# A change to a kernel

A Trainium2 kernel in raw Bass. Each change is traced through the code before it is run; then its result is given, and at the end why.

## The inputs

From the reference program:

~~~python
D_MODEL = 1024
BATCH = 1
SEQ = 512
DEPTH = 1
HEAD_DIM = 64
MOBA_HEADS = D_MODEL // (2 * HEAD_DIM)
DIFF_HEADS = D_MODEL // (4 * HEAD_DIM)
MOBA_WIDTH = MOBA_HEADS * HEAD_DIM
DIFF_QK_WIDTH = DIFF_HEADS * 2 * HEAD_DIM
DIFF_V_DIM = 2 * HEAD_DIM
DIFF_WIDTH = DIFF_HEADS * DIFF_V_DIM
MIX_WIDTH = MOBA_WIDTH + DIFF_WIDTH
IN_PROJ_WIDTH = 3 * MOBA_WIDTH + 2 * DIFF_QK_WIDTH + DIFF_WIDTH
MOBA_BLOCK = 256
MOBA_TOPK = 3
MOBA_QCHUNK = 32
DENSE_QBLOCK = 128
FFN_HIDDEN = ((8 * D_MODEL + 3 * 256 - 1) // (3 * 256)) * 256
ROPE_THETA = 10000.0
RMS_EPS = 1e-6
kernel_name = "hymba_moba_diffattn_swiglu"
_drawn_inputs = setup_inputs
def setup_inputs(seed: int = 0) -> dict:
    key = jax.random.key(seed)
    ks = jax.random.split(key, 17)
    f32 = jnp.float32
    def nrm(k, shape, scale):
        return jax.random.normal(k, shape, f32) * scale
    def gain(k, shape):
        return 1.0 + 0.02 * jax.random.normal(k, shape, f32)
    L = DEPTH
    return {
        "x": jax.random.normal(ks[0], (BATCH, SEQ, D_MODEL), f32),
        "attn_norm": gain(ks[1], (L, D_MODEL)),
        "w_in": nrm(ks[2], (L, D_MODEL, IN_PROJ_WIDTH), D_MODEL ** -0.5),
        "moba_q_norm": gain(ks[3], (L, HEAD_DIM)),
        "moba_k_norm": gain(ks[4], (L, HEAD_DIM)),
        "diff_q_norm": gain(ks[5], (L, HEAD_DIM)),
        "diff_k_norm": gain(ks[6], (L, HEAD_DIM)),
        "lambda_q1": nrm(ks[7], (L, HEAD_DIM), 0.1),
        "lambda_k1": nrm(ks[8], (L, HEAD_DIM), 0.1),
        "lambda_q2": nrm(ks[9], (L, HEAD_DIM), 0.1),
        "lambda_k2": nrm(ks[10], (L, HEAD_DIM), 0.1),
        "diff_subln": gain(ks[11], (L, DIFF_V_DIM)),
        "w_out": nrm(ks[12], (L, MIX_WIDTH, D_MODEL), MIX_WIDTH ** -0.5),
        "ffn_norm": gain(ks[13], (L, D_MODEL)),
        "w_gate": nrm(ks[14], (L, D_MODEL, FFN_HIDDEN), D_MODEL ** -0.5),
        "w_up": nrm(ks[15], (L, D_MODEL, FFN_HIDDEN), D_MODEL ** -0.5),
        "w_down": nrm(ks[16], (L, FFN_HIDDEN, D_MODEL), FFN_HIDDEN ** -0.5),
    }
def setup_inputs(seed=0):
    import zlib
    import numpy as np
    out = dict(_drawn_inputs(seed))
    spreads = {}
    factors = {'attn_norm': 2.757,
     'moba_q_norm': 8.0,
     'moba_k_norm': 8.0,
     'diff_q_norm': 4.857,
     'diff_k_norm': 4.754,
     'lambda_k1': 2.926,
     'lambda_q2': 7.528,
     'lambda_k2': 8.0,
     'diff_subln': 4.741,
     'ffn_norm': 4.152}
    for name, (base, spread) in spreads.items():
        noise = np.random.default_rng([zlib.crc32(name.encode()), seed]).standard_normal(out[name].shape)
        drawn = base * np.exp(spread * noise) if base else spread * noise
        out[name] = __import__('jax').numpy.asarray(drawn.astype(out[name].dtype))
    for name, factor in factors.items():
        out[name] = (out[name] * factor).astype(out[name].dtype)
    return out
~~~

## The kernel

This version passes the check below. Parts that the changes do not touch are left out, as marked.

~~~python
from contextlib import ExitStack
import concourse.bass as bass
from concourse import mybir
ALU = mybir.AluOpType
ACT = mybir.ActivationFunctionType
AX = mybir.AxisListType
F32 = mybir.dt.float32
F32R = mybir.dt.float32r
U32 = mybir.dt.uint32
P = 128
SEQ = 512
D = 1024
FFN = 2816
HEAD = 64
EPS = 1e-6
BLOCK = 256
TT = SEQ // P
KT = D // P
PAIRS = 8
MOBA_PAIRS = 4
FT = FFN // P
LAMBDA_INIT = 0.8 - 0.6 * 1.0
Q_GAIN, K_GAIN = KT, KT + PAIRS
RSQRT_OPS = 9
# ... lines 25 to 30 stand in the diff
def score_at(qt):
    return 2 * P if qt == 0 else 0
OUT_BANKS = ((0, 1, 7, 2), (4, 5, 6, 3))
G_OUT = 3 * PAIRS
G_FFN = G_OUT + KT
# ... lines 36 to 38 left out
HALF = SEQ // 2
KTH = KT // 2
SLOTS = 4
assert FT % 2 == 0
assert SEQ // BLOCK == 2, "MoBA is causal attention for two blocks only"
# ... lines 44 to 54 left out
PLACE = {q: n for n, q in enumerate(ORDER)}
PRODUCTS = len(ORDER)
AGAIN = SLOTS
FIRST = ((4, 0, 0), (4, 1, 1), (5, 0, 2), (5, 1, 3), (2, 0, 0), (2, 1, 1), (3, 0, 2), (3, 1, 3))
# ... lines 59 to 74 left out
def build(nc, x, wt, vec, gain2, lams, ident_in, mask_in, cos_in, sin_in, out):
    with ExitStack() as ctx:
        cursor = [16512]
        def place(name, shape, dt, at=None):
            n = 4
            for s in shape[1:]:
                n *= s
            if at is None:
                at = cursor[0]
                cursor[0] += n
            return nc.alloc_sbuf_tensor_at(name, shape, dt, offset=at), at
        def sem(name):
            return ctx.enter_context(nc.semaphore(name))
        X, _ = place("residual", [P, TT, D], F32)
        RAW, _ = place("w_raw", [P, 4, D], F32)
        WH, at_wh = place("w_hi", [P, 4, D], F32R)
        WL, at_wl = place("w_lo", [P, 4, D], F32R)
        ident, _ = place("ident", [P, P], F32)
        mask, _ = place("mask", [P, P], F32)
        cosT, at_cos = place("cos", [P, SEQ], F32)
        sinT, _ = place("sin", [P, SEQ], F32)
        small, _ = place("small", [P, 256], F32)
        QG, at_tmp = place("q_gained", [P, SEQ], F32)
        QR, _ = place("q_rotated", [P, SEQ], F32)
        QS, _ = place("q_roped", [P, SEQ], F32)
        KG, _ = place("k_gained", [P, SEQ], F32)
        KR, _ = place("k_rotated", [P, SEQ], F32)
        KS, _ = place("k_roped", [P, SEQ], F32)
        VT, _ = place("v_by_dim", [P, SEQ], F32)
        C1, _ = place("q1_kept", [P, SEQ], F32, at_tmp)
        V3, _ = place("q167_kept", [P, SEQ], F32, at_tmp + 2048)
        V2A, _ = place("q16_kept_0", [P, SEQ], F32, at_tmp + 2 * 2048)
        G0, _ = place("gate_first", [P, SEQ], F32, at_tmp + 3 * 2048)
        T1, _ = place("w_sum_1", [P, D], F32, at_tmp + 4 * 2048)
        U1, _ = place("up_second", [P, SEQ], F32, at_tmp + 6 * 2048)
        WO, _ = place("w_out_parts", [P, 2, D], F32R, at_tmp)
        KB = 1024
# ... lines 112 to 114 left out
        SC, _ = place("h2_sum_parts", [P, 5, 2, KTH, HALF], F32R, r0 + SHIFT)
        LATE = [place(f"down_raw_{n}", [P, D], F32, r0 + (4 * n if n < 5 else 34) * KB)[0] for n in range(6)]
        SN, _ = place("hidden_sums", [P, UNITS, HALF], F32, r0 + 22 * KB)
        RAW1, _ = place("w_raw_odd", [P, 4, D], F32, r0 + 40 * KB + SHIFT)
        G1, _ = place("gate_second", [P, SEQ], F32, r0 + 56 * KB + SHIFT)
        U0, _ = place("up_first", [P, SEQ], F32, r0 + 58 * KB + SHIFT)
        V2B, _ = place("q16_kept_1", [P, SEQ], F32, r0 + 60 * KB + SHIFT)
        HID, _ = place("hidden", [P, FT, SEQ], F32, r0 + 62 * KB + SHIFT)
        A1, _ = place("h2_first_parts", [P, 2, KT, HALF], F32R, r0 + 106 * KB + SHIFT)
        AR, _ = place("hidden_parts", [P, SLOTS, 2, SEQ], F32R, r0 + 106 * KB + 512)
        T2, _ = place("w_sum_2", [P, D], F32, at_cos)
        V2 = (V2A, V2B)
        r2 = r1 + 32 * KB
        VF, _ = place("v_turned", [P, TT, P], F32, r2)
        QF, _ = place("q_ready", [P, SEQ], F32, r2 + 8 * KB)
# ... lines 130 to 136 stand in the diff
        HN2, _ = place("h2_normed", [P, TT, D], F32, r2)
        JUNK2, _ = place("squares2", [P, D], F32, r2 + 16 * KB)
        G2, _ = place("ffn_gain", [P, D], F32, r2 + 20 * KB)
        r3 = r2 + 24 * KB
        H2R, _ = place("h2_by_dim", [P, KT, SEQ], F32, r3)
        SR, _ = place("h2_sums", [P, 4, KTH, HALF], F32, r2 + 2 * KB + SHIFT)
        PT, _ = place("probsT", [P, 2, TT, SEQ], F32, r3)
        JUNK, _ = place("squares", [P, 2, D], F32, r3 + 16 * KB)
        PR0, _ = place("probs_0", [P, 2, SEQ], F32, at_wh + 3 * 4 * D)
        PR1, _ = place("probs_1", [P, 2, SEQ], F32, at_wl + 3 * 4 * D)
        PR = (PR0, PR1)
        VEC = small[:, 0:28]
        IND = small[:, 26:28]
        NA = small[:, 32:48]
        NY = small[:, 64:80]
        NZ = small[:, 80:96]
        RQ = small[:, 96:104]
        SUM = small[:, 104:112]
        RS = small[:, 112:120]
        MX = small[:, 120:128]
        NB = small[:, 128:136]
        SS = small[:, 136:140]
        SO = small[:, 140:144]
# ... lines 160 to 164 left out
        EX = small[:, 160:176]
        EO = small[:, 176:180]
        XR = small[:, 180:184]
        ps = ctx.enter_context(nc.psum_tensor("ps", [P, 8, SEQ], F32))
# ... lines 169 to 196 left out
        qk_newton = sem("qk_newton_step")
        o_newton = sem("o_newton_step")
        h2_newton = sem("h2_newton_step")
        ex_ready = sem("eps_scaled")
# ... lines 201 to 219 left out
        msr_s = sem("mean_square_rows")
        msr_ev = sem("mean_square_rows_evacuated")
        rq_s = sem("q_scale_ready")
        kbc_s = sem("k_rstd_spread_ready")
# ... lines 224 to 236 left out
        pt_ev = sem("probsT_ready")
# ... lines 238 to 241 left out
        mh_s, ml_s = sem("mixed_hi_ready"), sem("mixed_lo_ready")
# ... lines 243 to 255 left out
        def from_(t, n):
            return not isinstance(t, int) or t >= n
        def turned(t, qt, a, moba):
            if moba:
                return t * 8 + (2 * qt + a + 1)
# ... lines 261 to 266 stand in the diff
            return (RAW, RAW1)[u % 2][:, ROLES.index(role)]
        def unit_raw_wait(engine, u, role):
            n = ROLES.index(role)
            if u % 2:
                engine.wait_ge(raw1_in[n], 16 * (u // 2 + 1))
# ... lines 272 to 296 left out
        def hidden_source(q, c):
# ... lines 298 to 300 left out
            rows, tokens = {"P1": (0, 0), "P2": (1, 0), "P7": (0, 1), "P4": (1, 1)}[q]
# ... lines 302 to 320 left out
        def _(sp):
# ... lines 322 to 325 left out
            def rotate(dst, src, evac, pool, done, p):
# ... lines 327 to 329 left out
                for b in range(4):
                    sp.dma_start(dst[32 * b:32 * b + 32], src[32 * (b ^ 1):32 * (b ^ 1) + 32]).then_inc(done, 16)
# ... lines 332 to 383 left out
            for u in range(UNITS):
                for role in ROLES:
                    unit_load(u, role)
                if u == 0:
                    sp.wait_ge(o_turn, PAIRS - MOBA_PAIRS)
# ... lines 389 to 392 left out
            for n, (tt, half, added) in enumerate(((0, 0, 1), (1, 0, 1), (0, 1, 2), (1, 1, 2), (2, 1, 3), (3, 1, 3),
                                                   (2, 0, 4), (3, 0, 5))):
                sp.wait_ge(y_add, added)
                sp.dma_start(out[tt, :, half * SEQ:(half + 1) * SEQ],
                             X[:, tt, half * SEQ:(half + 1) * SEQ]).then_inc(stored, 16)
# ... lines 398 to 415 left out
        def _(act):
            def split_hi(slot, loads):
                act.wait_ge(raw_in[slot], loads * 16)
                nc.scalar.activation(WH[:, slot], RAW[:, slot], ACT.Copy).then_inc(w_hi, 1)
# ... lines 420 to 423 left out
            def out_hi(g):
                if g == RING3:
# ... lines 426 to 428 left out
                    nc.scalar.activation(WO[:, 0], RAW[:, 3], ACT.Copy).then_inc(w_hi, 1)
                else:
# ... lines 431 to 433 left out
                    nc.scalar.activation(H1[:, k:k + 2, 0], RAW[:, g % 4].rearrange("p (k n) -> p k n", k=2),
                                         ACT.Copy).then_inc(w_hi, 1)
            def product_hi(n):
# ... lines 437 to 447 left out
                nc.scalar.activation(WH[:, n % SLOTS], product_source(n), ACT.Copy).then_inc(c_hi, 1)
            def evacuate(p, j, bank, SQ, G, ev, col, evs, o_used):
                act.wait_ge(w_used, p * 3 + (j + 1))
                if from_(p, 1):
                    act.wait_ge(ms_s, p)
                if o_used:
                    act.wait_ge(o_sq, p - (MOBA_PAIRS + 1))
                nc.scalar.activation(SQ[:], ps[:, bank], ACT.Square).then_inc(ev, 1)
                if from_(p, 1):
                    act.wait_ge(evs, p * 3)
                nc.scalar.activation(G[:], ps[:, bank], ACT.Copy, scale=VEC[:, bass.ds(p + col, 1)]).then_inc(ev, 1)
            def q_evac(p, o_used):
                evacuate(p, 0, 0, SQQ, QG, q_ev, Q_GAIN, q_step, o_used)
            def k_evac(p, o_used):
                evacuate(p, 1, 1, SQK, KG, k_ev, K_GAIN, k_step, o_used)
            def v_evac(p):
                act.wait_ge(w_used, p * 3 + 3)
                if from_(p, 1):
                    act.wait_ge(v_turn, p)
                nc.scalar.activation(VT[:], ps[:, 0], ACT.Copy).then_inc(v_ev, 1)
            def mean_square_copy(p):
# ... lines 469 to 476 stand in the diff
                    W = (qt + 1) * P
                    at = score_at(qt)
                    for a in range(2):
                        i = 2 * qt + a
                        if qt >= 2:
                            act.wait_ge(pt_s, turned(t, qt - 2, a, moba))
                        elif from_(t, 1):
                            moba_before = t - 1 < MOBA_PAIRS if isinstance(t, int) else moba
                            act.wait_ge(pt_s, turned(t - 1, qt + 2, a, moba_before))
                        nc.scalar.activation(PR[qt % 2][:, a, 0:W], ps[:, 2 + a, at:at + W], ACT.Exp,
                                             bias=NB[:, i:i + 1], scale=RQ[:, i:i + 1],
                                             accum_out=SUM[:, i:i + 1]).then_inc(ex_s, 1)
            def pt_copy(t, qt, moba):
                for a in maps(moba):
                    act.wait_ge(pt_s, turned(t, max(qt, 1) if moba else qt, a, moba))
                    if from_(t, 1):
                        act.wait_ge(pv_s, t)
                    bank, at = 4 + (a if moba else qt % 2), turned_at(qt, moba)
                    nc.scalar.activation(PT[:, a, 0:qt + 1, qt * P:(qt + 1) * P],
                                         ps[:, bank, at:at + (qt + 1) * P].rearrange("p (k q) -> p k q", q=P),
                                         ACT.Copy).then_inc(pt_ev, 1)
            def o_squares(t):
                act.wait_ge(pv_s, t + 1)
                act.wait_ge(ms_s, min(t + 2, PAIRS) if isinstance(t, int) else t + 2)
                for qt in range(TT):
                    qs = slice(qt * P, (qt + 1) * P)
                    ins = nc.scalar.activation(SQQ[:, qs], ps[:, 6, qs], ACT.Square, accum_out=SO[:, qt:qt + 1])
                ins.then_inc(o_sq, 1)
            def mix_hi(t, moba):
                if moba:
                    act.wait_ge(pv_s, t + 1)
                    nc.scalar.activation(MIX[:, t, 0], ps[:, 6], ACT.Copy).then_inc(mh_s, 1)
                else:
                    act.wait_ge(o_turn, t - (MOBA_PAIRS - 1))
                    nc.scalar.activation(MIX[:, t, 0], ps[:, 6], ACT.Copy, scale=SUBG).then_inc(mh_s, 1)
# ... lines 512 to 516 left out
            act.dma_start(ident[:], ident_in).then_inc(ident_in_s, 16)
# ... lines 518 to 522 left out
            for k in range(KT):
                act.wait_ge(x_turned, k + 1)
                nc.scalar.activation(H1[:, k, 0], ps[:, k], ACT.Copy, scale=VEC[:, k:k + 1]).then_inc(hh, 1)
# ... lines 526 to 551 left out
            with act.Fori(1, MOBA_PAIRS) as t:
# ... lines 553 to 566 left out
                mix_hi(t, True)
# ... lines 568 to 581 left out
            with act.Fori(MOBA_PAIRS + 1, PAIRS - 1) as t:
                project_hi(t + 1, 2)
                exps(t, 0, False)
                o_squares(t - 1)
                exps(t, 1, False)
                pt_copy(t, 0, False)
                pt_copy(t, 1, False)
                q_evac(t + 1, True)
                project_hi(t + 1, 3)
                pt_copy(t, 2, False)
                exps(t, 2, False)
                mix_hi(t - 1, False)
                k_evac(t + 1, True)
                pt_copy(t, 3, False)
                project_hi(t + 1, 4)
                mean_square_copy(t + 1)
                v_evac(t + 1)
            project_hi(8, 2)
            exps(7, 0, False)
            o_squares(6)
# ... lines 602 to 607 left out
            mix_hi(6, False)
# ... lines 609 to 613 left out
            mix_hi(PAIRS - 1, False)
            for n in range(SLOTS):
                product_hi(n)
            def h2_raw(tt):
                act.wait_ge(h2_turned, tt + 1)
                nc.scalar.activation(H2R[:, :, tt * P:(tt + 1) * P],
                                     ps[:, 0:2].rearrange("p b (k q) -> p (b k) q", q=P),
                                     ACT.Copy).then_inc(h2r_s, 1)
            def first_hi(tt):
                act.wait_ge(h2r_s, tt + 1)
                qs = slice(tt * P, (tt + 1) * P)
                nc.scalar.activation(A1[:, 0, :, qs], H2R[:, :, qs], ACT.Copy).then_inc(a1_hi, 1)
            def second_hi(tt):
                act.wait_ge(h2r_s, tt + 1)
                qs, qr = slice((tt - 2) * P, (tt - 1) * P), slice(tt * P, (tt + 1) * P)
                nc.scalar.activation(SC[:, 3:5, 0, :, qs], H2R[:, :, qr].rearrange("p (b k) q -> p b k q", b=2),
                                     ACT.Copy).then_inc(a2_hi, 1)
            def sum_hi(i, source, ready, n):
                act.wait_ge(ready, n)
                nc.scalar.activation(SC[:, i, 0], source, ACT.Copy).then_inc(sc_hi, 1)
            def keep_q1(u):
# ... lines 635 to 637 left out
                nc.scalar.activation(C1[:], ps[:, bank("Q1", u)], ACT.Copy).then_inc(c1_s, 1)
            def keep_q16(u):
# ... lines 640 to 642 left out
                nc.scalar.activation(V2[u % 2][:], ps[:, bank("Q6", u)], ACT.Copy).then_inc(v2_s, 1)
            def keep_q167(u):
# ... lines 645 to 647 left out
                nc.scalar.activation(V3[:], ps[:, bank("Q7", u)], ACT.Copy).then_inc(v3_s, 1)
# ... lines 649 to 658 left out
            def down_hi(s):
# ... lines 660 to 667 left out
                nc.scalar.activation(WH[:, n % SLOTS, 0:chunk_pairs(c) * SEQ], down_source(q, c),
                                     ACT.Copy).then_inc(c_hi, 1)
            def hidden_hi(s):
# ... lines 671 to 686 left out
                nc.scalar.activation(hidden_part(s, 0), hidden_source(q, c), ACT.Copy).then_inc(ah_s, 1)
# ... lines 688 to 734 left out
        def _(dve):
            def step(ins, chain, n):
                ins.then_inc(chain, 1)
                dve.wait_ge(chain, n)
            def rsqrt(src, n, scale, chain, turn, eps=None):
                a, y, z = (v[:, 0:n] for v in (NA, NY, NZ))
                at = turn * RSQRT_OPS
# ... lines 742 to 751 stand in the diff
                step(nc.vector.tensor_tensor(z, y, y, ALU.mult), chain, at + 3)
                step(nc.vector.scalar_tensor_tensor(out=z, in0=z, scalar=-0.5 * CUBIC, in1=a, op0=ALU.mult,
                                                    op1=ALU.mult), chain, at + 4)
                step(nc.vector.scalar_tensor_tensor(out=y, in0=z, scalar=1.5 * CUBIC, in1=y, op0=ALU.add,
                                                    op1=ALU.mult), chain, at + 5)
                step(nc.vector.scalar_tensor_tensor(out=z, in0=y, scalar=1.0 / CUBIC ** 2, in1=y, op0=ALU.mult,
                                                    op1=ALU.mult), chain, at + 6)
                step(nc.vector.tensor_tensor(z, z, a, ALU.mult), chain, at + 7)
                step(nc.vector.scalar_tensor_tensor(out=z, in0=z, scalar=-10.0 / 3.0, in1=z, op0=ALU.add,
                                                    op1=ALU.mult), chain, at + 8)
                step(nc.vector.scalar_tensor_tensor(out=y, in0=z, scalar=5.0, in1=y, op0=ALU.add, op1=ALU.mult),
                     chain, at + 9)
                return y
# ... lines 765 to 777 left out
                                            H1[:, k:k + 2, 0].bitcast(F32), ALU.subtract).then_inc(w_lo, 1)
            def product_lo(n):
                dve.wait_ge(c_hi, n + 1)
                nc.vector.tensor_tensor(WL[:, n % SLOTS], product_source(n), WH[:, n % SLOTS].bitcast(F32),
                                        ALU.subtract).then_inc(c_lo, 1)
# ... lines 783 to 798 stand in the diff
                nc.vector.tensor_tensor(S[:], G[:], cosT[:], ALU.mult).then_inc(step, 1)
            def rope_sin(p, R, S, ready, rot, step):
                dve.wait_ge(rot, p * 64 + 64)
                nc.vector.tensor_tensor(R[:], R[:], sinT[:], ALU.mult).then_inc(step, 1)
                dve.wait_ge(step, p * 3 + 2)
                nc.vector.tensor_tensor(ready[:], S[:], R[:], ALU.add).then_inc(step, 1)
            def q_rope(p):
                if from_(p, 1):
# ... lines 807 to 813 left out
            def v_scale(t):
                dve.wait_ge(v_turn, t + 1)
                if from_(t, 1):
# ... lines 817 to 819 left out
                nc.vector.tensor_tensor(VF[:], ps[:, 7].rearrange("p (t d) -> p t d", t=TT),
                                        XR.unsqueeze(2).broadcast_to([P, TT, P]), ALU.mult).then_inc(vf_s, 1)
            def k_norm(p):
# ... lines 823 to 826 left out
                nc.vector.tensor_tensor(KF[:], KS[:], ps[:, 7], ALU.mult).then_inc(kn_s, 1)
            def maxima(t, v):
# ... lines 829 to 831 left out
                at = P if v == 0 else first * P
# ... lines 833 to 838 left out
                for qt in VISITS[v]:
                    s0 = score_at(qt)
                    ins = nc.vector.tensor_reduce(MX[:, 2 * qt:2 * qt + 2], ps[:, 2:4, s0:s0 + (qt + 1) * P], AX.X,
                                                  ALU.max)
                ins.then_inc(mx_s, 1)
                dve.wait_ge(mx_s, n)
                dve.wait_ge(rq_s, t + 1)
                nc.vector.scalar_tensor_tensor(out=NB[:, i], in0=MX[:, i], scalar=-1.0, in1=RQ[:, i], op0=ALU.mult,
                                               op1=ALU.mult).then_inc(nb_s, 1)
            def norm(t, v, moba):
# ... lines 849 to 853 left out
                if not moba:
                    nc.vector.scalar_tensor_tensor(out=NL[:, first:first + blocks], in0=SUM[:, i:last:2], scalar=MLAM,
                                                   in1=RS[:, i + 1:last:2], op0=ALU.mult,
                                                   op1=ALU.mult).then_inc(lr_s, 1)
                    dve.wait_ge(lr_s, t * NV + (v + 1 - NV * MOBA_PAIRS))
                for qt in VISITS[v]:
                    W = (qt + 1) * P
                    p0, p1 = PR[qt % 2][:, 0, 0:W], PR[qt % 2][:, 1, 0:W]
                    if moba:
                        nc.vector.tensor_scalar(p0, p0, RS[:, 2 * qt:2 * qt + 1], None, ALU.mult).then_inc(pn_s, 1)
                        nc.vector.tensor_scalar(p1, p1, RS[:, 2 * qt + 1:2 * qt + 2], None,
                                                ALU.mult).then_inc(pn_s, 1)
# ... lines 866 to 868 left out
                if not moba and v == NV - 1:
                    sums = SUM.rearrange("p (t a) -> p t a", a=2)[:, :, 0]
                    nc.vector.scalar_tensor_tensor(out=EO, in0=sums, scalar=EPS, in1=sums, op0=ALU.mult,
                                                   op1=ALU.mult).then_inc(eo_s, 1)
            def o_norm(t):
                dve.wait_ge(o_sq, t - (MOBA_PAIRS - 1))
                dve.wait_ge(eo_s, t - (MOBA_PAIRS - 1))
                y = rsqrt(SO, TT, 1.0 / P, o_newton, t - MOBA_PAIRS, EO)
                nc.vector.tensor_tensor(ON[:], ps[:, 6].rearrange("p (t d) -> p t d", t=TT), y.unsqueeze(2).broadcast_to([P, TT, P]),
                                        ALU.mult).then_inc(on_s, 1)
            def mix_lo(t, moba):
                dve.wait_ge(mh_s, t + 1)
                if moba:
                    nc.vector.tensor_tensor(MIX[:, t, 1], ps[:, 6], MIX[:, t, 0].bitcast(F32),
                                            ALU.subtract).then_inc(ml_s, 1)
                else:
                    nc.vector.scalar_tensor_tensor(out=MIX[:, t, 1], in0=ps[:, 6], scalar=SUBG,
                                                   in1=MIX[:, t, 0].bitcast(F32), op0=ALU.mult,
                                                   op1=ALU.subtract).then_inc(ml_s, 1)
            dve.wait_ge(x_in[1], 16)
            nc.vector.scalar_tensor_tensor(out=JUNK[:, 1], in0=X[:, 1], scalar=1.0, in1=X[:, 1], op0=ALU.mult,
                                           op1=ALU.mult, accum_out=SS[:, 1:2]).then_inc(x_sq_dve, 1)
            project_lo(0, 0)
            dve.wait_ge(small_in, 16)
            for k in range(KT):
                dve.wait_ge(hh, k + 1)
                nc.vector.scalar_tensor_tensor(out=H1[:, k, 1], in0=ps[:, k], scalar=VEC[:, k:k + 1],
                                               in1=H1[:, k, 0].bitcast(F32), op0=ALU.mult,
                                               op1=ALU.subtract).then_inc(hl, 1)
            project_lo(0, 1)
            project_lo(0, 2)
# ... lines 900 to 908 stand in the diff
                step(nc.vector.tensor_tensor(LAM0[:, 2 * j * HEAD:(2 * j + 1) * HEAD],
                                             LAM0[:, 2 * j * HEAD:(2 * j + 1) * HEAD],
                                             LAM0[:, (2 * j + 1) * HEAD:(2 * j + 2) * HEAD], ALU.mult),
                     lam_step, j + 1)
                nc.vector.tensor_reduce(LP[:, j:j + 1], LAM0[:, 2 * j * HEAD:(2 * j + 1) * HEAD], AX.X,
                                        ALU.add).then_inc(lam_dot, 1)
            nc.vector.tensor_scalar(SUBG, VEC[:, 24:25], 1.0 - LAMBDA_INIT, None, ALU.mult)
            dve.wait_ge(lam_exp, 1)
            step(nc.vector.tensor_tensor(MLAM, LP[:, 3:4], LP[:, 2:3], ALU.subtract), lam_step, 3)
# ... lines 918 to 943 left out
            with dve.Fori(1, MOBA_PAIRS) as t:
# ... lines 945 to 959 left out
                mix_lo(t, True)
# ... lines 961 to 975 left out
            with dve.Fori(MOBA_PAIRS + 1, PAIRS - 1) as t:
                maxima(t, 0)
                project_lo(t + 1, 2)
                v_scale(t)
                norm(t, 0, False)
                maxima(t, 1)
                o_norm(t - 1)
                norm(t, 1, False)
                maxima(t, 2)
                project_lo(t + 1, 3)
                norm(t, 2, False)
                mix_lo(t - 1, False)
                q_rope(t + 1)
                k_rope_cos(t + 1)
                project_lo(t + 1, 4)
                scales(t + 1)
                k_rope_sin(t + 1)
                k_norm(t + 1)
            maxima(7, 0)
# ... lines 995 to 1002 left out
            mix_lo(6, False)
# ... lines 1004 to 1009 left out
            mix_lo(PAIRS - 1, False)
            def add_residual(half, tt):
                dve.wait_ge(wo_s, TT * half + tt + 1)
                at = (slice(None), tt, slice(half * SEQ, (half + 1) * SEQ))
                nc.vector.tensor_tensor(X[at], ps[:, OUT_BANKS[half][tt]], X[at], ALU.add).then_inc(res, 1)
# ... lines 1015 to 1035 left out
            def sum_3():
                dve.wait_ge(ss2_s, 2)
                nc.vector.tensor_tensor(SR[:, 3], H2R[:, KTH:KT, 0:HALF], SR[:, 1], ALU.add).then_inc(ss4_s, 1)
# ... lines 1039 to 1074 left out
            def hidden_second(u):
                dve.wait_ge(sg1_s, u + 1)
                dve.wait_ge(u1_s, u)
                nc.vector.tensor_tensor(HID[:, 2 * u:2 * u + 2, HALF:SEQ], G1[:].rearrange("p (f q) -> p f q", f=2),
                                        U1[:].rearrange("p (f q) -> p f q", f=2), ALU.mult).then_inc(hid_s, 1)
            def up_and_hidden_first(u):
# ... lines 1081 to 1085 left out
                nc.vector.tensor_tensor(HID[:, 2 * u:2 * u + 2, 0:HALF], G0[:].rearrange("p (f q) -> p f q", f=2),
                                        U0[:].rearrange("p (f q) -> p f q", f=2), ALU.mult).then_inc(hid_s, 1)
            def hidden_whole(n, G, sg, qs):
                dve.wait_ge(sg, 1)
                dve.wait_ge(c_used, n)
                nc.vector.tensor_tensor(HID[:, 0:2, qs], G[:].rearrange("p (f q) -> p f q", f=2),
                                        ps[:, FIRST[n - 1][0]].rearrange("p (f q) -> p f q", f=2),
                                        ALU.mult).then_inc(hid_s, 1)
# ... lines 1094 to 1126 left out
            def fold(q, tokens, half, banks, op, added):
                dve.wait_ge(c_used, done(PRODUCTS + step_at(q, CHUNKS - 1)))
                at = (slice(None), slice(2 * tokens, 2 * tokens + 2), slice(half * SEQ, (half + 1) * SEQ))
                if op == ALU.add:
                    nc.vector.tensor_tensor(X[at], X[at], ps[:, banks:banks + 2], ALU.add).then_inc(added, 1)
                else:
                    nc.vector.tensor_tensor(X[at], X[at], ps[:, banks:banks + 2], ALU.subtract).then_inc(added, 1)
# ... lines 1134 to 1140 left out
            for tt in range(TT):
# ... lines 1142 to 1148 left out
                nc.vector.scalar_tensor_tensor(out=HN2[:, tt], in0=X[:, tt], scalar=y, in1=G2[:], op0=ALU.mult,
                                               op1=ALU.mult).then_inc(hn, 1)
# ... lines 1151 to 1229 left out
            for t in range(2):
                dve.wait_ge(y_done, t + 1)
                at = (slice(None), 2 + t, slice(0, SEQ))
                nc.vector.tensor_tensor(X[at], ps[:, 6 + t], X[at], ALU.add).then_inc(y_add, 1)
        @block.tensor
        def _(pe):
            def product(dst, lh, ll, rh, rl, start, stop):
                nc.tensor.matmul(dst, lh, rh, start=start, stop=False, skip_group_check=True)
                nc.tensor.matmul(dst, lh, rl, start=False, stop=False, skip_group_check=True)
                return nc.tensor.matmul(dst, ll, rh, start=False, stop=stop, skip_group_check=True)
            def project(p, n):
                j, k = divmod(n, KT)
                if k == 0:
                    pe.wait_ge(w_hi, p * 3 + (j + 1))
                    pe.wait_ge(w_lo, p * 3 + (j + 1))
                    if j == 0 and from_(p, 1):
                        pe.wait_ge(v_ev, p)
                    if j == 1 and from_(p, 1):
# ... lines 1248 to 1250 left out
                if j == 0 and not from_(p, 1):
                    pe.wait_ge(hh, k + 1)
                    pe.wait_ge(hl, k + 1)
                w = slice(k * P, (k + 1) * P)
                ins = product(ps[:, j % 2], WH[:, j, w], WL[:, j, w], H1[:, k, 0], H1[:, k, 1], k == 0, k == KT - 1)
                if k == KT - 1:
                    ins.then_inc(w_used, 1)
            def mean_square_rows(p):
# ... lines 1259 to 1276 stand in the diff
                ins.then_inc(kb_s, 1)
            def turn_v(t):
                pe.wait_ge(v_ev, t + 1)
                pe.wait_ge(kn_s, t + 1)
                for tt in range(TT):
                    ins = nc.tensor.transpose(ps[:, 7, tt * P:(tt + 1) * P], VT[:, tt * P:(tt + 1) * P], ident[:])
                ins.then_inc(v_turn, 1)
            def scores(t, v):
# ... lines 1285 to 1288 left out
                if from_(t, 1) or v >= 1:
                    pe.wait_ge(ex_s, t * 8 + 2 * first)
                rows = (slice(0, HEAD), slice(HEAD, P))
                for qt in VISITS[v]:
                    W = (qt + 1) * P
                    at = score_at(qt)
                    for a in range(2):
                        ins = nc.tensor.matmul(ps[:, 2 + a, at:at + W], QF[rows[a], qt * P:W], KF[rows[a], 0:W],
                                               start=True, stop=True, skip_group_check=True)
                ins.then_inc(sc_s, 1)
            def turn_p(t, qt, moba):
                for a in maps(moba):
                    n = turned(t, qt, a, moba)
                    pe.wait_ge(pn_s, n)
                    if moba and qt == 1:
                        if from_(t, 1):
                            pe.wait_ge(pt_ev, n - 4)
                    elif from_(t, 1) or qt >= 1:
                        pe.wait_ge(pt_ev, n - 2)
                    bank, at = 4 + (a if moba else qt % 2), turned_at(qt, moba)
                    for kt in range(qt + 1):
                        ins = nc.tensor.transpose(ps[:, bank, at + kt * P:at + (kt + 1) * P],
                                                  PR[qt % 2][:, a, kt * P:(kt + 1) * P], ident[:])
                    ins.then_inc(pt_s, 1)
            def heads_out(t, part, moba):
                if part == 0:
                    pe.wait_ge(pt_ev, turned(t, TT - 1, 1 if moba else 0, moba))
                    pe.wait_ge(vf_s, t + 1)
                    if from_(t, 1):
                        pe.wait_ge(ml_s, t)
                if moba:
                    for kt in (2 * part, 2 * part + 1):
                        qs = slice(kt * P, SEQ)
                        for a in range(2):
                            rows = slice(a * HEAD, (a + 1) * HEAD)
                            ins = nc.tensor.matmul(ps[rows, 6, qs], VF[:, kt, rows], PT[:, a, kt, qs], start=kt == 0,
                                                   stop=kt == TT - 1, skip_group_check=True)
                else:
                    for qt in ((0, 1, 2), (3,))[part]:
                        qs = slice(qt * P, (qt + 1) * P)
                        for kt in range(qt + 1):
                            ins = nc.tensor.matmul(ps[:, 6, qs], PT[:, 0, kt, qs], VF[:, kt], start=kt == 0,
                                                   stop=kt == qt, skip_group_check=True)
                if part == 1:
                    ins.then_inc(pv_s, 1)
            def turn_o(t):
                pe.wait_ge(on_s, t - (MOBA_PAIRS - 1))
                for qt in range(TT):
                    ins = nc.tensor.transpose(ps[:, 6, qt * P:(qt + 1) * P], ON[:, qt], ident[:])
                ins.then_inc(o_turn, 1)
            def w_out(half, tt, k):
# ... lines 1340 to 1348 left out
                pe.wait_ge(ml_s, k + 1)
                qs = slice(tt * P, (tt + 1) * P)
                ins = product(ps[:, OUT_BANKS[half][tt]], MIX[:, k, 0, qs], MIX[:, k, 1, qs], wh, wl, k == 0, k == KT - 1)
                if (half, tt, k) == (0, TT - 1, KT - 3):
                    ins.then_inc(ring_used, 1)
                if k == KT - 1:
                    ins.then_inc(wo_s, 1)
            pe.wait_ge(ident_in_s, 16)
            for n in range(WARM):
                nc.tensor.matmul(ps[:, 0, 0:P], ident[:], ident[:], start=True, stop=True)
            for tt in range(TT):
                pe.wait_ge(x_in[tt], 16)
                for k in range(KT):
                    ins = nc.tensor.transpose(ps[:, k, tt * P:(tt + 1) * P], X[:, tt, k * P:(k + 1) * P], ident[:])
                    if tt == TT - 1:
                        ins.then_inc(x_turned, 1)
            for n in range(12):
                project(0, n)
            pe.wait_ge(hl, KT)
            for n in range(12, 17):
                project(0, n)
            mean_square_rows(0)
            for n in range(17, 19):
                project(0, n)
            mean_squares(0)
            for n in range(19, 24):
                project(0, n)
            def filler(p):
# ... lines 1377 to 1401 left out
            scores(0, 1)
            turn_p(0, 0, True)
            turn_p(0, 1, True)
            fill(5)
            scores(0, 2)
            turn_p(0, 2, True)
            fill(5)
            turn_p(0, 3, True)
            mean_square_rows(1)
            fill(3)
            mean_squares(1)
            fill(4)
            spread_k(1)
            heads_out(0, 0, True)
            heads_out(0, 1, True)
            scores(1, 0)
            turn_v(1)
            with pe.Fori(1, MOBA_PAIRS) as t:
                fill = filler(t + 1)
                fill(6)
                scores(t, 1)
                turn_p(t, 0, True)
                turn_p(t, 1, True)
                fill(5)
                scores(t, 2)
                turn_p(t, 2, True)
                fill(6)
                turn_p(t, 3, True)
                mean_square_rows(t + 1)
                fill(3)
                mean_squares(t + 1)
                fill(4)
                spread_k(t + 1)
                heads_out(t, 0, True)
                heads_out(t, 1, True)
# ... lines 1437 to 1440 left out
            scores(4, 1)
            turn_p(4, 0, False)
            turn_p(4, 1, False)
            fill(5)
            scores(4, 2)
            turn_p(4, 2, False)
            fill(6)
            turn_p(4, 3, False)
            mean_square_rows(5)
            fill(3)
            mean_squares(5)
            fill(4)
            spread_k(5)
            heads_out(4, 0, False)
            heads_out(4, 1, False)
            scores(5, 0)
            turn_v(5)
            with pe.Fori(MOBA_PAIRS + 1, PAIRS - 1) as t:
# ... lines 1459 to 1461 left out
                turn_p(t, 0, False)
                turn_p(t, 1, False)
                fill(5)
                scores(t, 2)
                turn_p(t, 2, False)
                turn_o(t - 1)
                fill(6)
                turn_p(t, 3, False)
                mean_square_rows(t + 1)
                fill(3)
                mean_squares(t + 1)
                fill(4)
                spread_k(t + 1)
                heads_out(t, 0, False)
                heads_out(t, 1, False)
# ... lines 1477 to 1481 left out
            turn_p(7, 0, False)
            turn_p(7, 1, False)
            fill(5)
            scores(7, 2)
            turn_p(7, 2, False)
            turn_o(6)
            fill(6)
            turn_p(7, 3, False)
# ... lines 1490 to 1502 left out
            def turn_h2(tt):
# ... lines 1504 to 1508 left out
                for k in range(KT):
                    ins = nc.tensor.transpose(ps[:, k // 4, (k % 4) * P:(k % 4 + 1) * P], HN2[:, tt, k * P:(k + 1) * P],
                                              ident[:])
                ins.then_inc(h2_turned, 1)
# ... lines 1513 to 1519 left out
            def first_product(i):
                bank, half, slot = FIRST[i]
# ... lines 1522 to 1527 left out
                for f in range(2):
# ... lines 1529 to 1532 left out
                    for k in range(KTH):
# ... lines 1534 to 1538 left out
                        ins = product(ps[:, bank, f * HALF:(f + 1) * HALF], WH[:, slot, w], WL[:, slot, w], rh, rl,
                                      half == 0 and f == 0 and k == 0, k == KTH - 1)
                ins.then_inc(c_used, 1)
            def gate_product(n):
# ... lines 1543 to 1566 left out
                for f in range(2):
                    for k in range(KTH):
# ... lines 1569 to 1575 left out
                        ins = product(ps[:, bank(q, u), f * HALF:(f + 1) * HALF], WH[:, n % SLOTS, w],
                                      WL[:, n % SLOTS, w], rh, rl,
                                      q in ("Q1", "Q2", "Q5") and f == 0 and k == 0, k == KTH - 1)
                ins.then_inc(c_used, 1)
# ... lines 1580 to 1595 left out
            for s in range(STEPS - TAIL):
# ... lines 1597 to 1606 left out
                for pair in range(chunk_pairs(s % CHUNKS)):
                    for t in range(2):
                        ins = down(s, pair, t)
                ins.then_inc(c_used, 1)
            for s in range(STEPS - TAIL, STEPS):
                down_ready(s)
            for t in range(2):
                for s in range(STEPS - TAIL, STEPS):
                    for pair in range(chunk_pairs(s % CHUNKS)):
                        ins = down(s, pair, t)
                ins.then_inc(y_done, 1)
# ... lines 1618 to 1670 left out
~~~

## The check

Each version is built for the chip and then run in the instruction-level simulator with its race detector on. The run must end, and the outputs must be finite and agree with the reference within bounds. A version can fail by a data race, a semaphore race, a deadlock, NaN or inf, wrong values, a read of memory that it has not written, or a refusal by the build. The simulator fills memory that was never written with NaN and refuses most reads of bytes that still belong to an earlier tile. The race detector takes semaphore waits and drains, with what follows from them, as order. Queue order serves between TensorE's matmuls and transposes, except in the row-tile case below; on another engine it does not order a compute instruction's write after an earlier compute instruction's read, whatever the distance. It also counts as data races, when nothing orders them, two engines on one PSUM bank and 32-partition quadrant, reads included; two matmuls from different row tiles of one tiling mode into one bank and quadrant; and two Pool instructions in which different Q7 cores both read or both write the same 16 partitions, the cores being counted from each operand's start partition. A wait on an engine's compute instruction covers its earlier compute instructions. Most reads of SBUF or PSUM bytes last written under another tensor's name are refused, padding included.

## Change 1, to the kernel above

~~~diff
--- before.py
+++ after.py
@@ -25,6 +25,7 @@
 CUBIC = 3.0 / 8.0
 RSQRT_MAGIC = 0x5F3759DF
 MASKED = -(2.0 ** 127)
+MS_ROWS = 97
 WARM = 4
 VISITS = ((0, 1), (2,), (3,))
 NV = len(VISITS)
@@ -130,7 +131,7 @@
         KF, _ = place("k_ready", [P, SEQ], F32, r2 + 10 * KB)
         SQQ, _ = place("q_squared", [P, SEQ], F32, r2 + 16 * KB)
         SQK, _ = place("k_squared", [P, SEQ], F32, r2 + 18 * KB)
-        MSR, _ = place("mean_square_rows", [P, SEQ], F32, r2 + 2 * KB)
+        MSR, _ = place("mean_square_rows", [P, 2, HALF], F32, r2 + 2 * KB)
         KBC, _ = place("k_rstd_spread", [P, TT, 2, HEAD], F32, r2 + 20 * KB)
         ON, _ = place("o_normed", [P, TT, P], F32, r2 + 22 * KB)
         LAM0, _ = place("lambda_in", [P, 4 * HEAD], F32, r2 + 22 * KB)
@@ -261,6 +262,8 @@
             return t * 4 + (4 * MOBA_PAIRS + qt + 1)
         def turned_at(qt, moba):
             return 3 * P if moba and qt == 0 else 0
+        def mean_square_banks(p):
+            return slice(4, 8, 3) if from_(p, MOBA_PAIRS + 2) else slice(6, 8)
         def maps(moba):
             return range(2) if moba else range(1)
         def unit_raw(u, role):
@@ -469,8 +472,8 @@
                 act.wait_ge(msr_s, p + 1)
                 if from_(p, 1):
                     act.wait_ge(ms_s, p)
-                rows = HEAD + 2
-                nc.scalar.activation(MSR[0:rows], ps[0:rows, 7], ACT.Copy).then_inc(msr_ev, 1)
+                nc.scalar.activation(MSR[0:MS_ROWS], ps[0:MS_ROWS, mean_square_banks(p), 0:HALF],
+                                     ACT.Copy).then_inc(msr_ev, 1)
             def exps(t, v, moba):
                 act.wait_ge(nb_s, t * NV + (v + 1))
                 for qt in VISITS[v]:
@@ -742,10 +745,7 @@
                 if eps is None:
                     step(nc.vector.tensor_scalar(a, src, scale, EPS, ALU.mult, ALU.add), chain, at + 1)
                 else:
-                    out, e = a, eps
-                    if n == 16:
-                        out, e = (v.rearrange("p (s c) -> p s c", c=2) for v in (a, eps))
-                    step(nc.vector.scalar_tensor_tensor(out=out, in0=src, scalar=scale, in1=e, op0=ALU.mult,
+                    step(nc.vector.scalar_tensor_tensor(out=a, in0=src, scalar=scale, in1=eps, op0=ALU.mult,
                                                         op1=ALU.add), chain, at + 1)
                 step(nc.vector.tensor_scalar(y.bitcast(U32), a.bitcast(U32), -0.5, float(RSQRT_MAGIC),
                                              ALU.mult, ALU.add), chain, at + 2)
@@ -783,16 +783,19 @@
             def scales(p):
                 dve.wait_ge(ms_s, p + 1)
                 if not from_(p, 1):
-                    dve.wait_ge(ex_ready, 1)
-                means = ps[:, 7].rearrange("p (s c) -> p s c", c=HEAD)[:, :, 0:2]
-                y = rsqrt(means, 16, 1.0, qk_newton, p, EX)
+                    dve.wait_ge(ex_ready, 2)
+                y = rsqrt(ps[:, 7, 0:SEQ:32], 16, 1.0, qk_newton, p, EX)
                 if from_(p, 1):
                     dve.wait_ge(kb_s, p)
-                y = y.rearrange("p (t j a) -> p t j a", t=TT, j=2)
-                nc.vector.tensor_copy(KBC[:], y[:, :, 1].unsqueeze(3).broadcast_to([P, TT, 2, HEAD])).then_inc(kbc_s, 1)
+                y = y.rearrange("p (g j f) -> p g j f", g=TT, j=2)
+                for half in range(2):
+                    spread = y[:, :, 1, half].rearrange("p (a j) -> p j a", a=2)
+                    nc.vector.tensor_copy(KBC[:, 2 * half:2 * half + 2],
+                                          spread.unsqueeze(3).broadcast_to([P, 2, 2, HEAD])).then_inc(kbc_s, 1)
                 if from_(p, 1):
                     dve.wait_ge(ex_s, p * 8)
-                nc.vector.tensor_scalar(RQ.rearrange("p (t a) -> p t a", a=2), y[:, :, 0], HEAD ** -0.5, None,
+                nc.vector.tensor_scalar(RQ.rearrange("p (f j a) -> p a j f", f=2, j=2),
+                                        y[:, :, 0].rearrange("p (a j) f -> p a j f", a=2), HEAD ** -0.5, None,
                                         ALU.mult).then_inc(rq_s, 1)
             def rope_cos(p, G, S, ev, step):
                 dve.wait_ge(ev, p * 2 + 2)
@@ -900,9 +903,10 @@
             dve.wait_ge(x_sq, 3)
             dve.wait_ge(x_sq_dve, 1)
             y = rsqrt(SS, TT, 1.0 / D, x_newton, 0)
-            nc.vector.tensor_scalar(EX.rearrange("p (t c) -> p t c", t=TT),
-                                    NA[:, 0:TT].unsqueeze(2).broadcast_to([P, TT, 4]), EPS, None,
-                                    ALU.mult).then_inc(ex_ready, 1)
+            for half in range(2):
+                nc.vector.tensor_scalar(EX.rearrange("p (a j s f) -> p f a j s", a=2, j=2, s=2)[:, half],
+                                        NA[:, 2 * half:2 * half + 2].unsqueeze(1).unsqueeze(3).broadcast_to([P, 2, 2, 2]),
+                                        EPS, None, ALU.mult).then_inc(ex_ready, 1)
             nc.vector.tensor_copy(XR, y).then_inc(xr_s, 1)
             dve.wait_ge(misc_in, 32)
             for j in range(2):
@@ -1259,18 +1263,30 @@
                 pe.wait_ge(k_ev, p * 2 + 1)
                 if from_(p, 1):
                     pe.wait_ge(vf_s, p)
-                for at, SQ in ((slice(0, 2), SQQ), (slice(HEAD, HEAD + 2), SQK)):
-                    ins = nc.tensor.matmul(ps[at, 7], IND, SQ[:], start=True, stop=True, skip_group_check=True)
+                if mean_square_banks(p) == slice(6, 8):
+                    if from_(p, 2):
+                        pe.wait_ge(ml_s, p - 1)
+                else:
+                    pe.wait_ge(pt_ev, turned(p - 1, 2, 0, False))
+                banks = (mean_square_banks(p).start, 7)
+                for half in range(2):
+                    for n, SQ in enumerate((SQQ, SQK)):
+                        at = 2 * n + half
+                        for a in range(2):
+                            rows = slice(a * HEAD, (a + 1) * HEAD)
+                            ins = nc.tensor.matmul(ps[32 * at:32 * at + 1, banks[a], 0:HALF], IND[rows, a:a + 1],
+                                                   SQ[rows, half * HALF:(half + 1) * HALF], start=True, stop=True,
+                                                   skip_group_check=True)
                 ins.then_inc(msr_s, 1)
             def mean_squares(p):
                 pe.wait_ge(msr_ev, p + 1)
-                rows = HEAD + 2
-                for tt in range(TT):
-                    ins = nc.tensor.transpose(ps[:, 7, tt * P:tt * P + rows], MSR[0:rows, tt * P:(tt + 1) * P],
-                                              ident[0:rows, 0:rows])
+                for n in range(TT):
+                    ins = nc.tensor.transpose(ps[:, 7, n * P:n * P + MS_ROWS],
+                                              MSR[0:MS_ROWS, n // 2, n % 2 * P:(n % 2 + 1) * P],
+                                              ident[0:MS_ROWS, 0:MS_ROWS])
                 ins.then_inc(ms_s, 1)
             def spread_k(p):
-                pe.wait_ge(kbc_s, p + 1)
+                pe.wait_ge(kbc_s, p * 2 + 2)
                 for tt in range(TT):
                     ins = nc.tensor.transpose(ps[:, 7, tt * P:(tt + 1) * P],
                                               KBC[:, tt].rearrange("p a e -> p (a e)"), ident[:])
~~~

### Trace

1. The diff, in order.
- It adds the constant `MS_ROWS = 97`.
- `MSR` becomes `[P, 2, HALF]` at the same offset, r2 + 2 KB.
- A new `mean_square_banks(p)` picks PSUM banks 4 and 7, or 6 and 7.
- `mean_square_copy` reads 97 partitions of two banks into `MSR` and increments `msr_ev`.
- `rsqrt` loses its rearrangement for n = 16.
- `scales` waits for `ex_ready` 2, reads bank 7 at stride 32, writes `KBC` in two copies (two `kbc_s` increments), and writes `RQ` with permuted indices.
- `EX` is filled by two instructions, with two `ex_ready` increments.
- `mean_square_rows` becomes eight matmuls of 64 rows, with a wait on `ml_s` or on `pt_ev`.
- `mean_squares` transposes 97 rows of `MSR`.
- `spread_k` waits for `kbc_s` at `p * 2 + 2`.

2. `MSR` held 512 fp32 values, 2048 bytes per partition. It now holds 2 × 256 × 4 = 2048 bytes. It spans r2 + 2 KB to r2 + 4 KB, between `VF` (2 KB at r2) and `QF` at r2 + 8 KB. No space changes.

3. Are the eight small matmuls legal? `at = 2 * n + half` gives 0, 1, 2, 3, so the outputs start at partitions 0, 32, 64 and 96, which are column tile starts. Stationary `IND[rows, a:a+1]` is [64, 1] and moving `SQ[rows, ...]` is [64, 256], both starting at partition 0 or 64. The output is [1, 256], 1 KB inside one bank. Row tile a = 0 writes `banks[0]` and a = 1 writes bank 7. The Trainium skill's PSUM page says different row tiles may not meet in one bank and quadrant; here each row tile has its own bank. That suspicion closes.

4. Does the layout survive to `scales`? Transpose n takes `MSR[0:97, n // 2, n % 2 * P ...]`, so n = 2a + j, with a the head and j the tile inside the half. Partition 32·(2s + f) lands in column 128n + 32(2s + f), with s being q or k and f the half. `ps[:, 7, 0:SEQ:32]` gives 16 columns in the order (a, j, s, f). Example: head 1, j = 0, k, half 1 gives n = 2 and column 256 + 96 = 352, which is index 11 = 8 + 0 + 2 + 1. This agrees.

5. `EX` is viewed as `(a j s f)`, and slice `[:, half]` has axes (a, j, s) = [2, 2, 2]. The source `NA[:, 2*half:2*half+2]` has shape [P, 1, 2, 1] after the unsqueezes, so j picks token tile 2·half + j. For `KBC`, `y[:, :, 1, half]` is viewed with p, j, a and fills tiles 2·half + j. For `RQ`, index `(f j a)` is 4f + 2j + a = 2·qt + a, matching `RQ[:, i:i+1]` in `exps`. Values agree.

6. Counts: `ex_ready` gets two increments and is awaited at 2. `kbc_s` gets two per pair: pair 0 needs 2, pair 1 needs 4, pair 7 needs 16. These match.

7. Does the copy read unwritten PSUM? Partitions such as 1 to 31 of banks 6 and 7 are not written by the new matmuls. The startup loop transposes X into `ps[:, k]` for k = 0..7 over all 128 partitions, so every bank was written. The values are finite and their transposed columns are skipped by the stride of 32.

8. Integer pairs before the loops. For p = 0, `from_(0, 6)` is false, so banks are 6 and 7. `from_(0, 2)` is false, so no `ml_s` wait is added. Bank 6 was last read by the `hh` and `hl` splits, and `pe.wait_ge(hl, KT)` stands before it; each `hl` follows its `hh`. For p = 1 the previous bank 6 reader is `mean_square_copy(0)`, covered by `pe.wait_ge(msr_ev, 1)` in `mean_squares(0)`, and `heads_out(0, ...)` comes later. Both pairs are ordered.

9. The first hardware loop: `with pe.Fori(1, MOBA_PAIRS) as t:` calls `mean_square_rows(t + 1)`. What does `mean_square_banks` return there? `from_` is `not isinstance(t, int) or t >= n`, and t is a run-time loop value; the code's own test `isinstance(t, int) else moba` in `exps` treats it so. Hence `from_(t + 1, 6)` is True on every trip, even for pairs 2, 3 and 4. The result is `slice(4, 8, 3)`, banks 4 and 7.

10. The comparison with `slice(6, 8)` is then false, so the emitted wait is `pe.wait_ge(pt_ev, turned(p - 1, 2, 0, False))`. With p - 1 = t this equals 4t + 16 + 2 + 1 = 4t + 19. Trip t = 1 needs 23, t = 2 needs 27, and t = 3 needs 31.

11. What can `pt_ev` reach on trip t = 1? MoBA numbering is `t * 8 + (2 * qt + a + 1)`, eight copies per pair. Pair 0 leaves 8. On trip 1, `turn_p(1, 0..3, True)` precedes the call and brings `pt_s` to 8 + 6 + 1 + 1 = 16. Each `pt_copy` waits on `pt_s` before incrementing `pt_ev`, and the existing `heads_out` wait asks for exactly 16 at pair 1. So `pt_ev` stops at 16.

12. Can anything lift it to 23? The seventeenth copy belongs to pair 2 and needs `pt_s` at 17 or more. That increment comes from `turn_p(2, 0, True)` on the PE queue, behind the wait for 23. ACT therefore stops on `pt_s` or earlier, and DVE stops on later PE results. The cycle is closed: PE needs `pt_ev`, ACT needs `pt_s`, and `pt_s` needs PE. On trip 3 the bound of 31 would fit under 32, but that trip is never reached.

13. The remaining integer call `mean_square_rows(5)` takes banks 6 and 7 with `ml_s` at 4. The diff loop takes bank 4 with 4t + 19, the count of `pt_copy(t, 2, False)`, the last earlier reader of bank 4 there. That choice is consistent for the loop it was written for.

14. Forecast: arithmetic, layout and tile legality hold, and no race was found in pairs 0 and 1. The first fault is at pair 2: the MoBA loop takes the branch meant for later pairs and waits for a count seven above what its inputs allow. It happens on every schedule, so the run should stop in a deadlock.

Verdict before the run: it deadlocks (chance of passing: 3 in 100).

### Result

The version deadlocked.

~~~text
DeadlockException: Deadlock detected!
simulate(): machine quiescent with 41 timeline(s) still parked — deadlock:
  core 0 I-160: parked on SemWait { wait: SyncWait { sync_type: semaphore, id: 162, ant_name: Some("q_evacuated"), wait_mode: sem_ge_reg, wait_value: None, wait_reg: Some("SP_tmp_157") }, receive_overhead_ns: 0 }
  core 0 I-1866: parked on SemWait { wait: SyncWait { sync_type: semaphore, id: 170, ant_name: Some("mean_squares"), wait_mode: sem_ge_reg, wait_value: None, wait_reg: Some("DVE_tmp_1863") }, receive_overhead_ns: 7 }
  core 0 I-356: parked on SemWait { wait: SyncWait { sync_type: semaphore, id: 119, ant_name: Some("product_lo_ready"), wait_mode: sem_ge_imm, wait_value: Some(75), wait_reg: None }, receive_overhead_ns: 8 }
  core 0 I-3631: parked on SemWait { wait: SyncWait { sync_type: semaphore, id: 188, ant_name: Some("probsT_ready"), wait_mode: sem_ge_reg, wait_value: None, wait_reg: Some("PE_tmp_3628") }, receive_overhead_ns: 29 }
[cut]
~~~

## Trying a fix

Steps 9 to 12 found it: I-3631, parked on `probsT_ready` with its bound in `PE_tmp_3628`, is the PE wait of step 10. Its bound is 23 while `pt_ev` stops at 16. I-1866, parked on `mean_squares`, is DVE waiting behind it. The message is cut.

~~~diff
--- before.py
+++ after.py
@@ -263,6 +263,6 @@
         def turned_at(qt, moba):
             return 3 * P if moba and qt == 0 else 0
-        def mean_square_banks(p):
-            return slice(4, 8, 3) if from_(p, MOBA_PAIRS + 2) else slice(6, 8)
+        def mean_square_banks(late):
+            return slice(4, 8, 3) if late else slice(6, 8)
         def maps(moba):
             return range(2) if moba else range(1)
@@ -469,9 +469,9 @@
                     act.wait_ge(v_turn, p)
                 nc.scalar.activation(VT[:], ps[:, 0], ACT.Copy).then_inc(v_ev, 1)
-            def mean_square_copy(p):
+            def mean_square_copy(p, late=False):
                 act.wait_ge(msr_s, p + 1)
                 if from_(p, 1):
                     act.wait_ge(ms_s, p)
-                nc.scalar.activation(MSR[0:MS_ROWS], ps[0:MS_ROWS, mean_square_banks(p), 0:HALF],
+                nc.scalar.activation(MSR[0:MS_ROWS], ps[0:MS_ROWS, mean_square_banks(late), 0:HALF],
                                      ACT.Copy).then_inc(msr_ev, 1)
             def exps(t, v, moba):
@@ -598,5 +598,5 @@
                 pt_copy(t, 3, False)
                 project_hi(t + 1, 4)
-                mean_square_copy(t + 1)
+                mean_square_copy(t + 1, True)
                 v_evac(t + 1)
             project_hi(8, 2)
@@ -1260,14 +1260,14 @@
                 if k == KT - 1:
                     ins.then_inc(w_used, 1)
-            def mean_square_rows(p):
+            def mean_square_rows(p, late=False):
                 pe.wait_ge(k_ev, p * 2 + 1)
                 if from_(p, 1):
                     pe.wait_ge(vf_s, p)
-                if mean_square_banks(p) == slice(6, 8):
+                if not late:
                     if from_(p, 2):
                         pe.wait_ge(ml_s, p - 1)
                 else:
                     pe.wait_ge(pt_ev, turned(p - 1, 2, 0, False))
-                banks = (mean_square_banks(p).start, 7)
+                banks = (mean_square_banks(late).start, 7)
                 for half in range(2):
                     for n, SQ in enumerate((SQQ, SQK)):
@@ -1484,5 +1484,5 @@
                 fill(6)
                 turn_p(t, 3, False)
-                mean_square_rows(t + 1)
+                mean_square_rows(t + 1, True)
                 fill(3)
                 mean_squares(t + 1)
~~~

The MoBA loop now takes banks 6 and 7 and waits for `ml_s` at t, reached by `mix_lo(t - 1, True)`. Only the later loop passes True, on both engines, so writer and copy agree on banks 4 and 7 and 4t + 19 is reachable there. The copy's calls for the early pairs are left out and likely rely on the default. A second fault in pairs 2 to 7, hidden until now, is the main risk. Chance of passing: 84 in 100.

The patched version passed the check.

The run confirms that choosing the banks and their wait by an explicit flag removes the deadlock and that pairs 0 to 7 then pass; it was not run on a chip, and no hunk was tested alone. The patch cures the fault and gives up no printed part of the change: banks 4 and 7 with the `pt_ev` wait remain in the later loop. For the early pairs' copy calls the try guessed at left-out lines that keep the default; the pass agrees with that guess.

## Why change 1 failed

The deciding rule: a semaphore wait above every count that can be reached while it blocks its engine never ends. By the code a chip would hang too; that was not run. Before the change, `mean_square_rows` wrote bank 7 alone and had no wait on `pt_ev`; its `from_(p, 1)` was true in both hardware loops by right, since their pairs start at 2 and 6.

The trace in hindsight. The forecast was right. Steps 9 to 12 decided it.

Step 12 is false in "needs `pt_s` at 17 or more. That increment comes from `turn_p(2, 0, True)`". `pt_copy` waits at `turned(2, max(0, 1), 0, True)` = 16 + 3 = 19, and that increment comes from `turn_p(2, 1, True)`. Both calls stand behind the wait for 23, so the cycle holds.

No step named a second fault, and none showed. The patched version keeps the matmul shapes, layout and counts of steps 3 to 6 (only the argument that picks the banks differs), and it keeps the later loop's bank choice and count that step 13 called consistent.

To carry over. When a helper treats every run-time loop value as past its threshold, evaluate any new branch built on it once for each loop that calls it, and compare the emitted wait on each trip with the count reachable there.
